# A change to a kernel

A Trainium2 kernel in Tile. Each change is traced through the code before it is run; then its result is given, and at the end why.

## The inputs

From the reference program:

~~~python
D_MODEL = 1024
BATCH = 1
SEQ = 256
DEPTH = 4
N_MIXERS = 3
BLOCK = 128
N_BUCKETS = 32
MAX_DISTANCE = 128
N_BIAS_CH = 16
DA_HEADS = 8
DA_QK_DIM = 64
DA_V_DIM = 2 * DA_QK_DIM
SB_HEADS = 16
SB_DIM = D_MODEL // SB_HEADS
SW_Q_HEADS = 16
SW_KV_HEADS = 4
SW_DIM = 64
SW_WINDOW = 128
D_FF = 2752
CONV_W = 3
EPS = 1e-6
NEG = -1e30
N_A = (DEPTH + 2) // 3
N_B = (DEPTH + 1) // 3
N_C = DEPTH // 3
DEPTH_2 = 1
D_MIX = D_MODEL
N_ATTN_HEADS = 8
ATTN_HEAD_DIM = 64
D_ATTN = N_ATTN_HEADS * ATTN_HEAD_DIM
D_POOL = D_MIX - D_ATTN
POOL_WINDOWS = (2, 4, 8, 16)
N_POOL_GROUPS = len(POOL_WINDOWS)
POOL_GROUP_DIM = D_POOL // N_POOL_GROUPS
D_IN = 3 * D_ATTN + D_POOL
MOBA_BLOCK = 256
MOBA_TOPK = 3
Q_CHUNK = 32
N_MEM = 256
XA_HEADS = 4
XA_HEAD_DIM = D_MODEL // XA_HEADS
D_FF_2 = 2816
MACARON_WEIGHT = 0.5
RMS_EPS = 1e-6
_drawn_inputs = setup_inputs
def setup_inputs(seed=0):
    out = dict(first_inputs(seed))
    for name, value in second_inputs(seed + 1).items():
        if name != "x":
            out[name + "_2"] = value
    return out
def setup_inputs(seed=0):
    import zlib
    import numpy as np
    out = dict(_drawn_inputs(seed))
    spreads = {}
    factors = {'sw_sinks': 4.658}
    for name, (base, spread) in spreads.items():
        noise = np.random.default_rng([zlib.crc32(name.encode()), seed]).standard_normal(out[name].shape)
        drawn = base * np.exp(spread * noise) if base else spread * noise
        out[name] = __import__('jax').numpy.asarray(drawn.astype(out[name].dtype))
    for name, factor in factors.items():
        out[name] = (out[name] * factor).astype(out[name].dtype)
    return out
~~~

## The kernel

This version passes the check below. Parts that the changes do not touch are left out, as marked.

~~~python
import math
from contextlib import ExitStack, contextmanager
import numpy as np
import concourse.bacc as bacc
import concourse.bass as bass
import concourse.tile as tile
from concourse import bass_utils, mybir
F32 = mybir.dt.float32
F32R = mybir.dt.float32r
AF = mybir.ActivationFunctionType
OP = mybir.AluOpType
AX = mybir.AxisListType
PSUM = bass.MemoryType.PSUM
DRAM = bass.MemoryType.DRAM
P = 128
T = 256
D = 1024
KT = 8
DEPTH = 4
D_FF = 2752
D_FF2 = 2816
NEG = -1e30
EPS = 1e-6
N_UNITS = 564
N_CHUNKS = N_UNITS // 2
PLAN = [
    dict(steps=(14, 15, 11, 0, 9, 0, 9, 2, 9, 2, 12), last=(18, 7, 9, 1, 4, 1, 7, 11, 5, 1, 6), q=(2, 6), k=(5, 2),
         q_hi="A", k_hi="V", k_lo="AA"),
    dict(steps=(14, 9, 3, 7, 4, 9, 2), last=(17, 8, 1, 8, 4, 9, 2), q=(2, 8), k=(2, 5), q_hi="A", k_hi="V", k_lo="AV"),
    dict(steps=(13, 8, 6, 4, 11, 8), last=(15, 8, 6, 0, 8, 2), q=(2, 8), k=(1, 8), q_hi="A", k_hi="A", k_lo="AA",
         norm="VVAV"),
    dict(steps=(14, 15, 11, 0, 9, 3, 9, 2, 9, 1, 12), last=(18, 7, 9, 1, 4, 0, 7, 11, 5, 1, 6), q=(2, 4), k=(6, 2),
         q_hi="A", k_hi="V", k_lo="AA"),
]
MIX_PLAN = dict(steps=(7, 13, 9, 7, 19, 1), last=(6, 17, 9, 10, 2, 7), norm="VVVV")
R_WAIT = (0, 4)
AHEAD = (3, 4, 4, 4)
XA_STEPS = (0, 13, 3, 6)
PACE = dict(mix=13, xa=8, ffn2=3)
NORM_AT = (24, 12, 16, 11)
V_AT = (6, 5, 4, 6)
POST_AT = (4, 3)
LAG = (9, 7, 8, 9)
WARM = 12
DIRECT_LAG = 7
GAINS = (
    ["attn_norm%d" % i for i in range(DEPTH)] + ["ffn_norm%d" % i for i in range(DEPTH)]
    + ["final_norm", "ffn1_pre_g_2", "ffn1_post_g_2", "mix_pre_g_2", "mix_post_g_2", "xa_pre_g_2",
       "mem_g_2", "xa_post_g_2", "ffn2_pre_g_2", "ffn2_post_g_2"]
)
GAIN_COL = {n: KT * i for i, n in enumerate(GAINS)}
SUBLN_COL = KT * len(GAINS)
PSCALE_COL = SUBLN_COL + 2
SINK_COL = PSCALE_COL + 4
CONV_COL = SINK_COL + 32
N_UP = 43
N_VEC = CONV_COL + DEPTH * 4 * N_UP
SW_HEADS = []
for _p in range(2):
    for _r in range(4):
        SW_HEADS.append((8 * _p + _r, 8 * _p + 4 + _r))
def up_cols(i):
    if i < 21:
        return [np.arange(128 * i, 128 * i + 128), np.arange(D_FF + 128 * i, D_FF + 128 * i + 128)]
    a = np.arange(128 * 21, D_FF)
    return [np.concatenate([a, D_FF + a])]
def t5_bucket(dist):
    d = np.maximum(dist, 0)
    large = 16 + (np.log(np.maximum(d, 1).astype(np.float32) / 16) / math.log(8.0) * 16).astype(np.int32)
    return np.where(d < 16, d, np.minimum(large, 31))
class Act:
    def __init__(self, hl, stacked=None):
        self.hl, self.h, self.l, self.done, self.stacked = hl, hl[:, 0], hl[:, 1], set(), stacked
class Net:
    def __init__(self, tc, ctx, A):
        self.tc = tc
        self.nc = tc.nc
        self.A = A
        self.side = []
        self.made = {}
        pool = lambda n, b, **k: ctx.enter_context(tc.tile_pool(name=n, bufs=b, **k))
        self.const = pool("const", 1)
        self.res = pool("res", 1)
        self.stage = pool("stage", 4)
        self.wsp = pool("wsp", 5)
        self.tmp = pool("tmp", 2)
        self.pu = pool("pu", 3, space=PSUM)
        self.psd = pool("psd", 5, space=PSUM)
        self.dram = pool("dram", 1, space=DRAM)
        self.rec = []
# ... lines 91 to 102 left out
    def dma_to(self, c):
        while self.n_dma <= min(c, N_CHUNKS - 1):
            i = self.n_dma
            t = self.stage.tile([P, 2048], F32, tag="stage", name="stage")
# ... lines 107 to 113 left out
            else:
                n = 2 if i == 1 else 1
                for q in range(n):
                    qs = slice(q * 2048 // n, (q + 1) * 2048 // n)
                    self.nc.sync.dma_start(out=t[:, qs], in_=self.A["w"][i, :, qs])
                    if i == 1 and q == 0:
                        self.nc.sync.dma_start(out=self.x[:, 6:8], in_=self.A["xT"][:, 6:8])
            self.chunks[i] = t
            self.n_dma += 1
    def split_to(self, u):
        while self.n_split <= min(u, N_UNITS - 1):
            self.dma_to(self.n_split // 2 + 3)
            gen = self.split_next(1024, self.lag)
            self.spawn(gen, next(gen))
    def split_next(self, step, lag=0):
        nc = self.nc
        i = self.n_split
        src = self.chunks[i // 2][:, (i % 2) * 1024:(i % 2) * 1024 + 1024]
        hi = self.wsp.tile([P, 1024], F32R, tag="whi", name="whi")
        lo = self.wsp.tile([P, 1024], F32R, tag="wlo", name="wlo")
        self.wunits[i] = (hi, lo)
        self.n_split += 1
        for o in range(0, 1024, step):
            s = slice(o, o + step)
            nc.scalar.activation(hi[:, s], src[:, s], AF.Copy)
            if lag:
                yield lag
            nc.vector.tensor_tensor(lo[:, s], src[:, s], hi[:, s].bitcast(F32), OP.subtract)
            yield 0
    def take(self, n=1):
        u, o = divmod(self.pos, 8)
        assert o + n <= 8
        if o <= 4 < o + n or o == 4:
            self.split_to(u + self.AHEAD)
            self.wunits.pop(u - 1, None)
        self.pos += n
        hi, lo = self.wunits[u]
        return hi[:, o * 128:(o + n) * 128], lo[:, o * 128:(o + n) * 128]
    def wblock(self, name, idx, rows, cols):
        self.rec.append((name, idx, rows, cols))
        return self.take(1)
    def mm(self, out, lhsT, rhs, start, stop):
        self.nc.tensor.matmul(out, lhsT, rhs, start=start, stop=stop, skip_group_check=True)
    def fm(self, specs, act, kts, first=True, last=True, rows=None, wide=False):
        ah, al = act.h, act.l
        for kt in kts:
            rw = rows[kt] if rows is not None else np.arange(128 * kt, 128 * kt + 128)
            while kt not in act.done:
                self.tick(act)
            for out, name, idx, cols, clear in specs:
                hi, lo = self.wblock(name, idx, rw, cols)
                start, stop = first and clear and kt == kts[0], last and kt == kts[-1]
                if wide:
                    if kt == act.stacked:
                        self.mm(out[:, 0], hi, ah[:, kt], start, False)
                        self.mm(out[:, 0], lo, al[:, kt], False, stop)
                    else:
                        self.mm(out, hi, act.hl[:, :, kt], start, False)
                        self.mm(out[:, 0], lo, ah[:, kt], False, stop)
                else:
                    self.mm(out, hi, ah[:, kt], start, False)
                    self.mm(out, hi, al[:, kt], False, False)
                    self.mm(out, lo, ah[:, kt], False, stop)
                self.tick()
    def tm(self, outs, name, idx, cols, act):
        ah, al = act.h, act.l
        n = len(cols) // 128
        shared = n == 2
        for kt in range(KT):
# ... lines 183 to 186 left out
            for t in range(2):
                ts = slice(128 * t, 128 * t + 128)
                self.mm(outs[t], ah[:, kt, ts], hi, kt == 0 and not (shared and t), False)
                self.mm(outs[t], al[:, kt, ts], hi, False, False)
                self.mm(outs[t], ah[:, kt, ts], lo, False, kt == KT - 1)
            self.tick()
    def spawn(self, gen, delay=0, act=None):
        self.side.append([self.pos + delay, gen, act])
    def tick(self, force=False):
        for item in list(self.side):
            if item in self.side and (force is True or item[0] <= self.pos or force and item[2] is force):
                try:
                    item[0] = self.pos + next(item[1])
                except StopIteration:
                    self.side.remove(item)
    def drain(self):
        while self.side:
            self.tick(True)
    def ubank(self):
        return self.pu.tile([P, 512], F32, tag="u", name="u")
    def sbank(self):
        return self.psd.tile([P, 512], F32, tag="s", name="s")
    def gain(self, name, j):
        c = GAIN_COL[name] + j
        return self.vec[:, c:c + 1]
    def pin(self):
        self.nc.scalar.preload_act_table_set("natural_log_exp_and_others")
    def zero(self, out):
        rows, n = out.shape[0], out.shape[-1]
        src = self.ones[P - rows:, 0:1].to_broadcast([rows, n])
        self.nc.scalar.activation(out, src, AF.Copy, scale=0.0)
    def exp_ln(self, out, in_, func, **kw):
        self.nc.scalar.activation(out, in_, func, **kw)
    def silu(self, out, in_):
        self.nc.scalar.activation(out, in_, AF.Silu)
    def new_act(self, tag="xt", pool=None):
        pool = pool or self.res
        return Act(pool.tile([P, 2, KT, T], F32R, tag=tag, name=tag))
    def scaled_split(self, act, j, src, gcol):
        nc = self.nc
        h, l = act.h, act.l
        act.done.add(j)
        nc.scalar.activation(h[:, j], src, AF.Copy, scale=gcol)
        nc.vector.scalar_tensor_tensor(l[:, j], src, gcol, h[:, j].bitcast(F32), op0=OP.mult, op1=OP.subtract)
    def sumsq(self, j, src, n=KT, scale=None, key="ss", late=False):
        nc = self.nc
        kw = {} if scale is None else {"scale": scale}
        if j == 0:
            self.acc[key] = self.tmp.tile([P, T], F32, tag="acc" + key, name="acc" + key, bufs=1)
            nc.scalar.activation(self.acc[key], src, AF.Square, **kw)
            return lambda: None
        sq = self.tmp.tile([P, T], F32, tag="sq", name="sq")
# ... lines 239 to 243 left out
        def add():
            nc.vector.tensor_tensor(self.acc[key], self.acc[key], sq, OP.add)
            self.summed[key] = j + 1
        return add
    def ones_sum(self, acc):
        ps = self.sbank()
        self.mm(ps[:, :T], self.ones, acc, True, self.late is None)
        if self.late is not None:
            self.mm(ps[:, :T], self.ones, self.late, False, True)
            self.late = None
        return ps[:, :T]
    def rsqrt_of(self, out, src, scale):
        nc = self.nc
        ln = self.tmp.tile([P, T], F32, tag="ln", name="ln", bufs=1)[:, 0:out.shape[-1]]
        self.exp_ln(ln, src, AF.Ln, scale=scale, bias=self.eps)
        self.exp_ln(out, ln, AF.Exp, scale=-0.5)
    def norm_r(self, key="ss"):
        r = self.tmp.tile([P, T], F32, tag="r", name="r")
        if key == "direct":
            self.rsqrt_of(r, self.total, 1.0 / D)
            return r
        assert self.summed.pop(key) == KT
        self.rsqrt_of(r, self.ones_sum(self.acc[key]), 1.0 / D)
        return r
    def start_norm(self, f=None, tok=False, delay=10, wait=0):
        self.r = self.rq = self.rtok = None
        def gen():
            while self.summed.get("ss") != KT:
                yield 1
            yield wait
            self.r = self.norm_r()
            if f is not None:
                self.rq = self.tmp.tile([P, T], F32, tag="rq", name="rq", bufs=1)
                self.nc.scalar.activation(self.rq, self.r, AF.Copy, scale=f)
            yield 8
            if tok:
                self.rtok = self.tok_r(self.r)
        self.spawn(gen(), delay)
    def start_direct(self):
        self.r = None
        def gen():
            while self.total is None:
                yield 1
            self.r = self.norm_r("direct")
        self.spawn(gen(), 8)
    def tok_r(self, r):
        ps = self.sbank()
        for t in range(2):
            self.nc.tensor.transpose(ps[:, 128 * t:128 * t + 128], r[:, 128 * t:128 * t + 128], self.ident)
        rt = self.tmp.tile([P, 2], F32, tag="rtok", name="rtok")
        self.nc.vector.tensor_copy(rt, ps[:, 0:T].rearrange("p (t c) -> p t c", t=2)[:, :, 0])
        return rt
    def feed(self, act, j, g, split=True):
        nc, src, gcol = self.nc, self.x[:, j], self.gain(g, j)
        nc.scalar.activation(act.h[:, j], src, AF.Copy, scale=gcol)
        add = self.sumsq(j, src)
        def low():
            nc.vector.scalar_tensor_tensor(act.l[:, j], src, gcol, act.h[:, j].bitcast(F32), op0=OP.mult,
                                           op1=OP.subtract)
            act.done.add(j)
            add()
            yield 0
        self.spawn(low(), 1, act)
    def out_proj(self, name, idx, act, rows, evac, order=tuple(range(KT))):
        cols = [np.arange(128 * c, 128 * c + 128) for c in range(KT)]
        banks = [self.ubank() for _ in range(3)]
        at = lambda c: banks[c // 2][:, (c % 2) * T:(c % 2) * T + T]
        def step(cs, i):
            self.fm([(at(c), name, idx, cols[c], c % 2 == 0) for c in cs], act, order[i:i + 1], i == 0, i == KT - 1,
                    rows=rows)
# ... lines 314 to 325 left out
    def residual_evac(self, act, g):
        def evac(c, ps):
            self.nc.vector.tensor_tensor(self.x[:, c], self.x[:, c], ps, OP.add)
            self.feed(act, c, g)
        return evac
    def copy(self, e, out, in_):
        if e == "A":
            self.nc.scalar.activation(out, in_, AF.Copy)
        else:
            self.nc.vector.tensor_copy(out, in_)
    def q_parts(self, pool, ps):
        q = self.scaled(pool, ps, self.rq, "q", 2)
        plan = self.plan
        qs = pool.tile([P, 2, T], F32R, tag="qs", name="qs")
        def gen():
            self.copy(plan["q_hi"], qs, q.unsqueeze(1).to_broadcast([P, 2, T]))
            yield plan["q"][1]
            for j in range(2):
                own, other = slice(64 * j, 64 * j + 64), slice(64 - 64 * j, 128 - 64 * j)
                nc = self.nc
                nc.vector.tensor_tensor(qs[other, j], q[own], qs[own, j].bitcast(F32), OP.subtract)
            self.made[id(qs)] = qs
        self.spawn(gen(), plan["q"][0])
        return qs
    def k_parts(self, pool, ps, tag="", bufs=2):
        k = self.scaled(pool, ps, self.r, "k", 2)
        plan = self.plan
        ks = pool.tile([P, 2, T], F32R, tag="ks" + tag, name="ks" + tag, bufs=bufs)
        kl = self.klow[self.n_klow % len(self.klow)]
        self.n_klow += 1
        def gen():
            self.copy(plan["k_hi"], ks, k.unsqueeze(1).to_broadcast([P, 2, T]))
            yield plan["k"][1]
            for j in range(2):
                own, other = slice(64 * j, 64 * j + 64), slice(64 - 64 * j, 128 - 64 * j)
                self.nc.vector.tensor_tensor(kl[own, j], k[own], ks[own, j].bitcast(F32), OP.subtract)
                self.copy(plan["k_lo"][j], ks[other, j], ks[own, j])
            self.made[id(ks)] = ks
        self.spawn(gen(), plan["k"][0])
        return ks, kl
    def parts_made(self, q, k):
        while id(q) not in self.made or id(k[0]) not in self.made:
            yield 1
    def head_product(self, out, j, q, queries, k, keys, keys_first=False):
        own = slice(64 * j, 64 * j + 64)
        if isinstance(k, tuple):
            ks, kl = k
            parts = [(q[:, j, queries], ks[:, j, keys]), (q[:, j, queries], kl[:, j, keys])]
        else:
            parts = [(q[own, queries], k[own, keys])]
        for n, (a, b) in enumerate(parts):
            if keys_first:
                a, b = b, a
            self.mm(out, a, b, n == 0, n == len(parts) - 1)
    def scores(self, pool, qT, kT, khalf, bt, init):
        nc = self.nc
        s = pool.tile([P, 2, 384], F32, tag="s", name="s")
        mx = pool.tile([P, 4], F32, tag="mx", name="mx")
# ... lines 384 to 394 left out
        nm = pool.tile([P, 4], F32, tag="nm", name="nm")
        sm = pool.tile([P, 4], F32, tag="sm", name="sm")
# ... lines 397 to 404 left out
    def transposed(self, pool, a, ps):
        for i, o in ((0, 0), (1, 128), (2, 256)):
            self.nc.tensor.transpose(ps[:, o:o + 128], a[:, o:o + 128], self.ident)
    def load_bias(self, pool, kind, chans):
        bt = pool.tile([P, 2, 256], F32, tag="bt", name="bt", bufs=self.bt_bufs)
        c0, c1 = chans
        if kind == "alibi":
            self.nc.sync.dma_start(out=bt, in_=self.A["alibi"][c0:c0 + 2].rearrange("h p c -> p h c"))
            return bt
        src = self.bt_d[kind]
        src = src[c0:c1 + 1:c1 - c0]
        self.nc.sync.dma_start(out=bt, in_=src.rearrange("h p c -> p h c"))
        return bt
    def da_head(self, pool, oT, h, slot, q, k, vget):
# ... lines 419 to 426 left out
        rs = pool.tile([P, 4], F32, tag="rs", name="rs")
        nc.vector.reciprocal(rs, sm)
        nc.vector.tensor_scalar(rs[:, 2:4], rs[:, 2:4], self.nlam[:, slot:slot + 1], None, op0=OP.mult)
        a = pool.tile([P, 384], F32, tag="a", name="a")
# ... lines 431 to 439 left out
        aT = pool.tile([P, 384], F32, tag="aT", name="aT")
# ... lines 441 to 449 left out
        sq = pool.tile([P, T], F32, tag="osq", name="osq")
# ... lines 451 to 455 left out
        ro = pool.tile([P, T], F32, tag="ro", name="ro")
        self.rsqrt_of(ro, ss, 1.0 / 128)
        yield steps[7]
        f = pool.tile([P, T], F32, tag="of", name="of")
# ... lines 460 to 465 left out
    def sb_block(self, pool, oT, b, q, k, vget):
        nc = self.nc
        steps = self.plan["last" if b == 7 else "steps"][1:]
        zm = pool.tile([P, 2, 384], F32, tag="s", name="zm")
        e = pool.tile([P, 2, 384], F32, tag="e", name="e")
        sp = pool.tile([P, 2, 384], F32, tag="sp", name="sp")
        sh = pool.tile([P, 2, 384], F32R, tag="sh", name="sh")
        sl = pool.tile([P, 2, 384], F32R, tag="sl", name="sl")
# ... lines 474 to 480 left out
        self.exp_ln(e, e, AF.Exp, scale=-1.0)
# ... lines 482 to 486 left out
        yield steps[2]
        nc.vector.tensor_tensor(sl, sp, sh.bitcast(F32), OP.subtract)
        yield steps[3]
        aT = pool.tile([P, 2, 384], F32, tag="aT2", name="aT2")
        c0 = self.sbank().rearrange("p (j q) -> p j q", j=2)
        c1 = self.sbank()[:, 0:256].rearrange("p (j q) -> p j q", j=2)
        for n, t in enumerate((sh, sl)):
            self.mm(c0, self.tri_r, t[:, :, 0:256], n == 0, False)
            self.mm(c0[:, :, 128:256], self.ones_r, t[:, :, 256:384], False, n == 1)
            self.mm(c1, self.tri_r, t[:, :, 256:384], n == 0, n == 1)
        nc.vector.tensor_tensor(aT[:, :, 0:256], zm[:, :, 0:256], c0, OP.subtract)
        nc.vector.tensor_tensor(aT[:, :, 256:384], zm[:, :, 256:384], c1, OP.subtract)
        self.exp_ln(aT, aT, AF.Exp)
        yield steps[4]
        while vget(b) is None:
            yield 1
        yield from self.pv_pair(oT, b, aT, vget(b), (0, 1), steps[5])
    def pv_pair(self, oT, b, aT, vv, heads, wait):
        v, vo = vv
        po = self.sbank()
        for t, qs, ks in ((0, slice(0, 256), slice(0, 256)), (1, slice(128, 256), slice(256, 384))):
            for j in range(2):
                vs = slice(vo + 64 * heads[j], vo + 64 * heads[j] + 64)
                self.mm(po[64 * j:64 * j + 64, qs], v[:, t, vs], aT[:, j, ks], t == 0, t == 1)
        nc = self.nc
        nc.scalar.activation(oT.h[:, b], po[:, 0:T], AF.Copy)
        yield wait
        nc.vector.tensor_tensor(oT.l[:, b], po[:, 0:T], oT.h[:, b].bitcast(F32), OP.subtract)
        oT.done.add(b)
    def sm_block(self, pool, oT, b, q, k, vget, sinks, nxt, last):
        nc = self.nc
        steps = self.plan["last" if last else "steps"][1:]
        bt = self.bts.pop(b)
        if sinks is not None:
            yield from self.parts_made(q, k)
        if sinks is None:
            init = lambda j: -3e38
        else:
            init = lambda j: sinks[:, 2 * j:2 * j + 1]
        s, nm, sm = self.scores(pool, q, k, None, bt, init)
        nxt(b)
        if sinks is not None:
            es = pool.tile([P, 4], F32, tag="es", name="es")
            nc.vector.tensor_tensor(es, sinks, nm, OP.add)
            self.exp_ln(es, es, AF.Exp)
        yield steps[0]
        if sinks is not None:
            nc.vector.tensor_tensor(sm, sm, es, OP.add)
        rs = pool.tile([P, 4], F32, tag="rs", name="rs")
        nc.vector.reciprocal(rs, sm)
        for j in range(2):
            for t in range(2):
                sl = slice(0, 128) if t == 0 else slice(128, 384)
                c = 2 * j + t
                if self.plan["norm"][c] == "A":
                    nc.scalar.activation(s[:, j, sl], s[:, j, sl], AF.Copy, scale=rs[:, c:c + 1])
                else:
                    nc.vector.tensor_scalar(s[:, j, sl], s[:, j, sl], rs[:, c:c + 1], None, op0=OP.mult)
        yield steps[1]
        aT = pool.tile([P, 2, 384], F32, tag="aT2", name="aT2")
        for j in range(2):
            ps = self.sbank()
            self.transposed(pool, s[:, j], ps)
            nc.scalar.activation(aT[:, j], ps[:, 0:384], AF.Copy)
            if j == 0:
                yield steps[2]
        yield steps[3]
        while vget(b) is None:
            yield 1
        yield from self.pv_pair(oT, b, aT, vget(b), (0, 1), steps[4])
    def scaled(self, pool, ps, r, tag, bufs=4):
        t = pool.tile([P, T], F32, tag=tag, name=tag, bufs=bufs)
        self.scaled_ins = self.nc.vector.tensor_tensor(t, ps, r, OP.mult).ins
        return t
    def v_unit(self, vs, i, pool, name, idx, c0, xt, bufs=2):
        bank = self.ubank()
        outs = [bank[:, 0:256], bank[:, 256:512]]
        self.tm(outs, name, idx, np.arange(c0, c0 + 256), xt)
        v = pool.tile([P, 2, 256], F32, tag="v", name="v", bufs=bufs)
        for t in range(2):
            self.nc.scalar.activation(v[:, t], outs[t], AF.Copy, scale=self.rtok[:, t:t + 1])
        def ready():
            vs[i] = v
            yield 0
        self.spawn(ready(), self.v_at)
    def wide_unit(self, bank, name, idx, cols, act, kts=tuple(range(KT)), rows=None):
        out = bank.rearrange("p (a t) -> p a t", a=2)
        self.fm([(out, name, idx, cols, True)], act, kts, rows=rows, wide=True)
        return out
    def unit(self, name, idx, cols, act, kts=tuple(range(KT)), rows=None):
        u = self.ubank()
        self.fm([(u[:, :T], name, idx, cols, True)], act, kts, rows=rows)
        return u[:, :T]
    def units(self, name, idx, cols, act, kts=tuple(range(KT)), rows=None):
        us = [self.ubank()[:, :T] for _ in cols]
        self.fm([(u, name, idx, c, True) for u, c in zip(us, cols)], act, kts, rows=rows)
        return us
    def attn_layer(self, layer, xt):
        nc = self.nc
        mixer, slot = layer % 3, layer // 3
        self.plan = PLAN[layer]
        self.v_at = V_AT[layer]
        self.lag = LAG[layer]
        self.AHEAD = AHEAD[layer]
        with ExitStack() as st:
            pool = st.enter_context(self.tc.tile_pool(name="attn%d" % layer, bufs=2))
            oT = self.new_act("o", st.enter_context(self.tc.tile_pool(name="attno%d" % layer, bufs=1)))
            name = ("da_w_qkv", "sb_w_qkv", "sw_w_qkv")[mixer]
            blk = lambda c: np.arange(c, c + 128)
            self.start_norm(0.125, True, NORM_AT[layer])
            if layer == 0:
                self.spawn(self.small_constants(), 30)
            vs = {}
            rows = None
            if mixer == 2:
                self.bts = {b: self.load_bias(pool, 1, SW_HEADS[b]) for b in range(2)}
                vget = lambda b: vs.get(0) and (vs[0], 128 * (b // 4))
                def nxt(b):
                    if b + 2 < 8:
                        self.bts[b + 2] = self.load_bias(pool, 1, SW_HEADS[b + 2])
                def block(b, ps):
                    q = self.q_parts(pool, ps)
                    sk = self.vec[:, SINK_COL + 4 * b:SINK_COL + 4 * b + 4]
                    plan = self.plan["last" if b == 7 else "steps"]
                    self.spawn(self.sm_block(pool, oT, b, q, kk[b // 4], vget, sk, nxt, b == 7), plan[0], oT)
                rows = [np.concatenate([np.arange(64 * h, 64 * h + 64) for h in SW_HEADS[b]]) for b in range(8)]
                k0, k1, q0 = self.units(name, slot, [blk(D), blk(D + 128), rows[0]], xt)
                kk = [self.k_parts(pool, k, str(i), 1) for i, k in enumerate((k0, k1))]
                block(0, q0)
                self.v_unit(vs, 0, pool, name, slot, D + 256, xt)
                for b in range(1, 8):
                    block(b, self.unit(name, slot, rows[b], xt))
            else:
                vget = lambda h: vs.get(h // 2) and (vs[h // 2], 128 * (h % 2))
                if layer == 0:
                    self.bts = {}
                    self.spawn(self.bias_tables(pool), 2)
                    banks = [self.ubank(), self.ubank()]
                    self.tm(banks, name, slot, np.arange(2 * D, 2 * D + 512), xt)
                    def first_v():
                        v = pool.tile([P, 2, 512], F32, tag="v0", name="v0", bufs=1)
                        for t in range(2):
                            nc.scalar.activation(v[:, t], banks[t], AF.Copy, scale=self.rtok[:, t:t + 1])
                        vs.update({i: v[:, :, 256 * i:256 * i + 256] for i in range(2)})
                        yield 0
                    self.spawn(first_v(), 11)
                elif mixer == 0:
                    self.bts = {h: self.load_bias(pool, 0, (2 * h, 2 * h + 1)) for h in range(2)}
                for h in range(8):
                    cols = [blk(128 * h), blk(D + 128 * h)]
                    if h == 0 and layer == 0:
                        b = self.ubank()
                        q, k = b[:, :T], b[:, T:]
                        self.fm([(q, name, slot, cols[0], True), (k, name, slot, cols[1], False)], xt, range(KT))
                        q, k = self.q_parts(pool, q), self.k_parts(pool, k)
                    elif h == 0:
                        q, k = self.units(name, slot, cols, xt)
                        q, k = self.q_parts(pool, q), self.k_parts(pool, k)
                    else:
                        q = self.q_parts(pool, self.unit(name, slot, cols[0], xt))
                        k = self.k_parts(pool, self.unit(name, slot, cols[1], xt))
                    head = self.da_head(pool, oT, h, slot, q, k, vget) if mixer == 0 else self.sb_block(
                        pool, oT, h, q, k, vget)
                    self.spawn(head, self.plan["last" if h == 7 else "steps"][0], oT)
                    if h // 2 not in vs and h in (0, 2, 4, 7):
                        self.v_unit(vs, h // 2, pool, name, slot, 2 * D + 128 * (h // 2 * 2), xt, 3)
            xf = self.new_act()
            self.out_proj("w_o", layer, oT, rows, self.residual_evac(xf, "ffn_norm%d" % layer))
        return xf
    def ffn_layer(self, layer, xf, nxt):
        nc = self.nc
        name = "ffn_w_up"
        cv = lambda i, part, tap: self.vec[:, CONV_COL + ((layer * 4 + tap) * N_UP + 2 * i + part):][:, 0:1]
        with ExitStack() as st:
            pool = st.enter_context(self.tc.tile_pool(name="ffn%d" % layer, bufs=2))
            gp = st.enter_context(self.tc.tile_pool(name="ffng%d" % layer, bufs=1))
            ga = Act(gp.tile([P, 2, 22, T], F32R, tag="ghl", name="ghl"), 21)
            gh, gl = ga.h, ga.l
            gz = gl[:, 21]
            self.zero(gz[64:])
            ub = [gp.tile([P, 2, 258], F32, tag="ub%d" % i, name="ub%d" % i) for i in range(3)]
            for t in ub:
                nc.gpsimd.memset(t[:, :, 0:2], 0.0)
            self.lag = 6
            self.AHEAD = 4
            self.start_norm(delay=27)
            order = [0, 21] + list(range(1, 21))
            lead = [up_cols(0), up_cols(21)]
            banks = [self.ubank(), self.ubank()]
            def gate(n, i, bank):
                np_ = len(up_cols(i))
                m = P if np_ == 2 else 64
                while self.r is None:
                    yield 1
                u = ub[n % 3]
                nc.vector.tensor_tensor(
                    u[:, 0:np_, 2:258], bank[:, 0:np_ * T].rearrange("p (a t) -> p a t", t=T),
                    self.r.unsqueeze(1).to_broadcast([P, np_, T]), OP.mult)
                yield 2
                y = pool.tile([P, 2, T], F32, tag="y", name="y")
                for p in range(np_):
                    nc.scalar.activation(y[:, p], u[:, p, 2:258], AF.Identity, scale=cv(i, p, 2), bias=cv(i, p, 3))
                def taps(p):
                    for tap in (1, 0):
                        nc.vector.scalar_tensor_tensor(y[:, p], u[:, p, tap:tap + T], cv(i, p, tap), y[:, p],
                                                       op0=OP.mult, op1=OP.add)
                yield 2
                taps(0)
                yield 1
                gs = pool.tile([P, T], F32, tag="gs", name="gs")
                self.silu(gs[:m], y[:m, 0])
                if np_ == 2:
                    taps(1)
                yield 4
                g = pool.tile([P, T], F32, tag="g", name="g")
                if np_ == 2:
                    nc.vector.tensor_tensor(g, gs, y[:, 1], OP.mult)
                else:
                    nc.scalar.activation(g[:64], y[64:128, 0], AF.Copy)
                    nc.vector.tensor_tensor(g[:64], gs[:64], g[:64], OP.mult)
                nc.scalar.activation(gh[:m, i], g[:m], AF.Copy)
                if np_ == 1:
                    nc.scalar.activation(gz[:64], g[:64], AF.Copy)
                if n == 21:
                    self.pin()
                yield 4
                low = gl[:, i] if np_ == 2 else gh[64:, i]
                nc.vector.tensor_tensor(low, g[:m], gh[:m, i].bitcast(F32), OP.subtract)
                ga.done.add(i)
            def start(n, i, bank, delay=0):
                gen = gate(n, i, bank)
                self.spawn(gen, delay or next(gen), ga)
            self.fm([(b[:, p * T:p * T + T], name, layer, cols, p == 0)
                     for b, parts in zip(banks, lead) for p, cols in enumerate(parts)], xf, range(KT))
            for n, i in enumerate(order):
                if n >= 2:
                    bank = self.ubank()
                    for p, cols in enumerate(up_cols(i)):
                        self.fm([(bank[:, p * T:p * T + T], name, layer, cols, True)], xf, range(KT))
                    start(n, i, bank)
                else:
                    start(n, i, banks[n], 8 * n)
            xn = self.new_act()
            rows = [np.arange(128 * kt, 128 * kt + 128) for kt in range(21)]
            rows.append(np.tile(np.arange(128 * 21, D_FF), 2))
            def after(c, ps):
                for n in range(2):
                    nc.vector.tensor_tensor(self.x[:, c], self.x[:, c], ps[:, n], OP.add)
                nxt(xn, c)
            self.down("ffn_w_down", layer, ga, order, after, rows)
            self.lag = 4
        return xn
    def down(self, name, idx, act, order, after, rows=None):
        cols = [np.arange(128 * c, 128 * c + 128) for c in range(KT)]
        outs = [self.ubank().rearrange("p (a t) -> p a t", a=2) for _ in range(2)]
        self.fm([(out, name, idx, c, True) for out, c in zip(outs, cols)], act, order, rows=rows, wide=True)
        for c in range(2):
            after(c, outs[c])
        for c in range(2, KT):
            after(c, self.wide_unit(self.ubank(), name, idx, cols[c], act, order, rows))
    def swiglu(self, tag, xt, rget, down):
        nc = self.nc
        with ExitStack() as st:
            pool = st.enter_context(self.tc.tile_pool(name=tag, bufs=2))
            gp = st.enter_context(self.tc.tile_pool(name=tag + "g", bufs=1))
            ga = Act(gp.tile([P, 2, 22, T], F32R, tag="ghl", name="ghl"))
            gh, gl = ga.h, ga.l
            self.lag = 6
            rget()
            names = ["%s_%s_2" % (tag, w) for w in ("w_gate", "w_up")]
            blk = lambda i: np.arange(128 * i, 128 * i + 128)
            pair = lambda: [b.rearrange("p (a t) -> p a t", a=2) for b in (self.ubank(), self.sbank())]
            def gate(i, outs):
                u = pool.tile([P, 2, T], F32, tag="u", name="u")
                for p in range(2):
                    nc.scalar.activation(u[:, p], outs[p][:, 1], AF.Copy)
                yield 1
                for p in range(2):
                    nc.vector.tensor_tensor(u[:, p], outs[p][:, 0], u[:, p], OP.add)
                while self.r is None:
                    yield 1
                nc.vector.tensor_tensor(u, u, self.r.unsqueeze(1).to_broadcast([P, 2, T]), OP.mult)
                yield 3
                gs = pool.tile([P, T], F32, tag="gs", name="gs")
                self.silu(gs, u[:, 0])
                yield 3
                g = pool.tile([P, T], F32, tag="g", name="g")
                nc.vector.tensor_tensor(g, gs, u[:, 1], OP.mult)
                nc.scalar.activation(gh[:, i], g, AF.Copy)
                if i == 21:
                    self.pin()
                yield 3
                nc.vector.tensor_tensor(gl[:, i], g, gh[:, i].bitcast(F32), OP.subtract)
                ga.done.add(i)
            lead = [pair(), pair()]
            self.fm([(lead[i][p], names[p], 0, blk(i), True) for i in range(2) for p in range(2)], xt, range(KT),
                    wide=True)
            for i in range(22):
                if i < 2:
                    self.spawn(gate(i, lead[i]), 7 * i, ga)
                else:
                    outs = pair()
                    for p in range(2):
                        self.fm([(outs[p], names[p], 0, blk(i), True)], xt, range(KT), wide=True)
                    gen = gate(i, outs)
                    self.spawn(gen, next(gen), ga)
            down(ga)
            self.lag = 4
    def wide_evac(self, evac):
        def after(c, ps):
            t = self.tmp.tile([P, T], F32, tag="ln", name="ln", bufs=1)
            self.nc.scalar.activation(t, ps[:, 1], AF.Copy)
            self.nc.vector.tensor_tensor(t, ps[:, 0], t, OP.add)
            evac(c, t)
        return after
    def post_evac(self, gcol, late=False):
        def after(c, ps):
            add = self.sumsq(c, ps, key="post", late=late)
            self.nc.scalar.activation(self.f[:, c], ps, AF.Copy, scale=gcol(c))
            add()
        return after
    def post_apply(self, act, g, pace, direct=False):
        nc = self.nc
        if direct:
            total = self.sbank()[:, 0:T]
            warm = self.sbank()
        r = self.norm_r("post")
        if direct:
            for _ in range(WARM):
                self.mm(warm[:, 0:P], self.ones_r, self.ones_r, True, True)
        yield 2
        def apply(c):
            nc.vector.tensor_tensor(self.f[:, c], self.f[:, c], r, OP.mult)
            nc.vector.tensor_tensor(self.x[:, c], self.x[:, c], self.f[:, c], OP.add)
        apply(0)
        for c in range(KT):
            if direct:
                self.direct_feed(act, c, g, total)
            if c + 1 < KT:
                apply(c + 1)
            if not direct:
                self.feed(act, c, g)
            yield pace
    def direct_feed(self, act, c, g, total):
        nc = self.nc
        self.scaled_split(act, c, self.x[:, c], self.gain(g, c))
        sq = self.tmp.tile([P, T], F32, tag="sq", name="sq")
        nc.scalar.activation(sq, self.x[:, c], AF.Square)
        def add():
            self.mm(total, self.ones, sq, c == 0, c == KT - 1)
            if c == KT - 1:
                self.total = total
            yield 0
        self.spawn(add(), DIRECT_LAG)
    def token_major(self, act):
        while len(act.done) < KT:
            yield 1
        yield 100
        self.xk = self.f.rearrange("p c t -> p (c t)").rearrange("p (t d) -> p t d", t=2)
        for t in range(2):
            for h in range(2):
                ps = self.sbank()
                for c in range(4):
                    self.nc.tensor.transpose(ps[:, 128 * c:128 * c + 128],
                                             self.x[:, 4 * h + c, 128 * t:128 * t + 128], self.ident)
                self.nc.scalar.activation(self.xk[:, t, 512 * h:512 * h + 512], ps, AF.Copy)
                yield 30
    def finish(self, act, out):
        nc = self.nc
        y = self.x.rearrange("p c t -> p (c t)").rearrange("p (t d) -> p t d", t=2)
        ss = self.fp.tile([P, 2, 2], F32, tag="fss", name="fss")
        st = self.fp.tile([P, 2], F32, tag="fst", name="fst")
        ah, al = act.h, act.l
        name = "ffn2_w_down_2"
        def product(bank, t, kt, parts):
            hi, lo = parts
            ts = slice(128 * t, 128 * t + 128)
            self.mm(bank, ah[:, kt, ts], hi, kt == 0, False)
            self.mm(bank, al[:, kt, ts], hi, False, False)
            self.mm(bank, ah[:, kt, ts], lo, False, kt == 21)
        def evac(bank, t, h):
            sq = self.fp.tile([P, 512], F32, tag="fsq", name="fsq")
            nc.scalar.activation(sq, bank, AF.Square, accum_out=ss[:, t, h:h + 1])
            if h == 1:
                r = st[:, t:t + 1]
                nc.vector.tensor_tensor(r, ss[:, t, 0:1], ss[:, t, 1:2], OP.add)
                self.rsqrt_of(r, r, 1.0 / D)
            cs = slice(512 * h, 512 * h + 512)
            nc.vector.scalar_tensor_tensor(y[:, t, cs], bank, 0.5, self.grow[:, cs], op0=OP.mult, op1=OP.mult)
        def last(t):
            r = st[:, t:t + 1]
            a, x = y[:, t], self.xk[:, t]
            nc.scalar.activation(a[:, 0:256], a[:, 0:256], AF.Copy, scale=r)
            nc.gpsimd.tensor_tensor(a[:, 0:256], a[:, 0:256], x[:, 0:256], OP.add)
            for c0, c1 in ((256, 640), (640, 1024)):
                nc.vector.scalar_tensor_tensor(a[:, c0:c1], a[:, c0:c1], r, x[:, c0:c1], op0=OP.mult, op1=OP.add)
                nc.sync.dma_start(out=out[t, :, c0:c1], in_=a[:, c0:c1])
            (nc.scalar if t else nc.sync).dma_start(out=out[t, :, 0:256], in_=a[:, 0:256])
        for h in range(2):
            banks = [self.ubank() for _ in range(2)]
            held = []
            for kt in range(22):
                for i in range(4):
                    c = 512 * h + 128 * i
                    self.rec.append((name, 0, np.arange(128 * kt, 128 * kt + 128), np.arange(c, c + 128)))
                parts = self.take(4)
                while kt not in act.done:
                    self.tick(act)
                if h == 0 or kt < 18:
                    for t in range(2):
                        product(banks[t], t, kt, parts)
                    self.tick()
                else:
                    held.append((kt, parts))
            for t in range(2):
                for kt, parts in held:
                    product(banks[t], t, kt, parts)
                evac(banks[t], t, h)
                if h == 1:
                    last(t)
# ... lines 907 to 911 left out
                    def rmem():
                        self.rmem = self.norm_r("mem")
                        yield 6
                        self.rmtok = self.tok_r(self.rmem)
# ... lines 916 to 926 left out
    def pool_group(self, pool, oT, g, ps):
        nc = self.nc
        p = pool.tile([P, 272], F32, tag="pp", name="pp")
        nc.gpsimd.memset(p[:, 0:16], 0.0)
        nc.vector.tensor_tensor(p[:, 16:272], ps, self.r, OP.mult)
        ic = pool.tile([P, T], F32, tag="ic", name="ic", bufs=1)
# ... lines 933 to 935 left out
        for i in range(g + 1):
            sh = 1 << i
            dst = pool.tile([P, 272], F32, tag="ps%d" % (i % 2), name="ps%d" % (i % 2), bufs=1)
# ... lines 939 to 941 left out
        d = pool.tile([P, T], F32, tag="pd", name="pd", bufs=1)
# ... lines 943 to 955 left out
        def nxt(b):
            if b + 2 < 4:
                self.bts[b + 2] = self.load_bias(pool, "alibi", (2 * b + 4, 2 * b + 5))
# ... lines 959 to 973 left out
    def xa_head(self, pool, oT, h, q):
# ... lines 975 to 980 left out
        mx = pool.tile([P, 4], F32, tag="mx", name="mx")
        sm = pool.tile([P, 4], F32, tag="sm", name="sm")
        rs = pool.tile([P, 4], F32, tag="rs", name="rs")
        s = pool.tile([P, 2, 256], F32, tag="s", name="s")
# ... lines 985 to 994 left out
        for kt in range(2):
# ... lines 996 to 998 left out
        aT = pool.tile([P, 2, 256], F32, tag="aT2", name="aT2")
# ... lines 1000 to 1012 left out
    def xa(self, xt, pool, oT):
        blk = lambda n: np.arange(128 * n, 128 * n + 128)
        for h in range(4):
            ps = self.units("xa_wq_2", 0, [blk(2 * h), blk(2 * h + 1)], xt)
            q = [self.scaled(pool, p, self.rq, "q", 5) for p in ps]
            self.spawn(self.xa_head(pool, oT, h, q), XA_STEPS[0], oT)
    def prelude(self, small):
        nc, A, c = self.nc, self.A, self.const
        tile_ = lambda n, s, d=F32: c.tile(s, d, name=n)
        self.x = self.res.tile([P, KT, T], F32, name="x")
        self.vec = tile_("vec", [P, N_VEC])
        self.oh = small.tile([32, 400], F32, name="oh")
        self.mk = small.tile([16, 2, 384], F32, name="mk")
        self.rv = small.tile([16, 2, 384], F32, name="rv")
        self.lamt = small.tile([64, 4, 2], F32, name="lamt")
        self.lprod = small.tile([64, 4], F32, name="lprod")
        self.tri = small.tile([P, P], F32, name="tri")
# ... lines 1030 to 1067 left out
    def bias_rows(self, pb):
        nc = self.nc
        self.rows_d = self.dram.tile([2, 16, 384], F32, name="rows_d")
        self.bt_d = self.dram.tile([2, 16, P, 256], F32, name="bt_d")
        nc.vector.tensor_tensor(self.rv[:, 0], pb[:16, 0:384], self.mk[:, 0], OP.add)
        nc.sync.dma_start(out=self.rows_d[0], in_=self.rv[:, 0])
        self.dma_to(3)
        self.toeplitz(0, 0, 4)
    def bias_tables(self, pool):
        self.bts[0] = self.load_bias(pool, 0, (0, 1))
        yield 16
        self.bts[1] = self.load_bias(pool, 0, (2, 3))
        self.toeplitz(0, 4, 8)
        yield 24
        self.toeplitz(0, 8, 16)
    def window_rows(self):
        self.nc.vector.tensor_tensor(self.rv[:, 1], self.rv[:, 0], self.mk[:, 1], OP.add)
        self.nc.sync.dma_start(out=self.rows_d[1], in_=self.rv[:, 1])
        self.toeplitz(1, 0, 16)
    def toeplitz(self, n, c0, c1):
        first = self.rows_d[n, c0]
        src = bass.AP(tensor=first.tensor, offset=first.offset + 127, ap=[[384, c1 - c0], [-1, P], [1, 256]])
        self.nc.sync.dma_start(out=self.bt_d[n, c0:c1], in_=src)
    def small_constants(self):
# ... lines 1092 to 1097 left out
        ls = self.tmp.tile([P, 4], F32, tag="ls", name="ls", bufs=1)
# ... lines 1099 to 1121 left out
    def final_feed(self, act, j):
        x = self.x[:, j]
        self.scaled_split(act, j, x, self.gfin[:, j:j + 1])
        self.sumsq(j, x)()
        self.sumsq(j, x, scale=self.gain("final_norm", j), key="fin")()
    def start_final(self):
        self.r = None
        self.spawn(self.final_r(), 10)
    def final_r(self):
# ... lines 1131 to 1133 left out
        t = self.tmp.tile([P, T], F32, tag="fin", name="fin", bufs=1)
        nc.vector.tensor_tensor(t, ss, r, OP.mult)
        nc.vector.tensor_tensor(t, t, r, OP.mult)
        rr = self.tmp.tile([P, T], F32, tag="rr", name="rr", bufs=1)
# ... lines 1138 to 1144 left out
    def run(self, out):
        with self.tc.manual_schedule(), ExitStack() as low:
            pool = low.enter_context(self.tc.tile_pool(name="low", bufs=1))
            self.klow = [pool.tile([P, 2, T], F32R, name="klow%d" % i) for i in range(2)]
            self.n_klow = 0
            with self.tc.tile_pool(name="small", bufs=1) as small:
                xt = self.prelude(small)
                xf = self.attn_layer(0, xt)
            self.body(xf, out, low)
    def body(self, xf, out, low):
        nc = self.nc
        def nxt_of(layer):
            if layer + 1 < DEPTH:
                return lambda act, c: self.feed(act, c, "attn_norm%d" % (layer + 1))
            return self.final_feed
        xt = self.ffn_layer(0, xf, nxt_of(0))
        for layer in range(1, DEPTH):
# ... lines 1162 to 1164 left out
        with ExitStack() as st:
            b2 = st.enter_context(self.tc.tile_pool(name="b2", bufs=1))
            self.f = b2.tile([P, KT, T], F32, name="f")
            mp = st.enter_context(self.tc.tile_pool(name="mt", bufs=1))
            self.mt = self.new_act("mt", mp)
            def load_mem():
                ms = {}
                for j in range(KT + 1):
                    if j < KT:
                        ms[j] = mp.tile([P, T], F32, tag="mem", name="mem", bufs=2)
                        nc.gpsimd.dma_start(out=ms[j], in_=self.A["memT"][:, j])
                    yield 12
                    if j:
                        m = ms.pop(j - 1)
                        self.scaled_split(self.mt, j - 1, m, self.gain("mem_g_2", j - 1))
                        self.sumsq(j - 1, m, key="mem")()
                    yield 4
# ... lines 1182 to 1185 left out
            with ExitStack() as s2:
                kv = s2.enter_context(self.tc.tile_pool(name="kv", bufs=1))
                self.mK = kv.tile([P, KT, T], F32, name="mK")
                self.mV = kv.tile([P, 2, D], F32, name="mV")
                xm = self.new_act()
                self.spawn(self.post_apply(xm, "mix_pre_g_2", PACE["mix"]), POST_AT[0], xm)
                self.start_norm(0.125, True, wait=R_WAIT[0])
                self.mem_units(0, 8)
                oT = self.new_act("o", kv)
                with self.tc.tile_pool(name="mix", bufs=2) as pool:
# ... lines 1196 to 1203 left out
                with self.tc.tile_pool(name="xa", bufs=2) as pool:
# ... lines 1205 to 1209 left out
            self.fp = st.enter_context(self.tc.tile_pool(name="fin", bufs=1))
            self.grow = self.fp.tile([P, D], F32, name="grow")
# ... lines 1212 to 1237 left out
def feature_major(a):
    return np.ascontiguousarray(a.reshape(T, KT, P).transpose(2, 1, 0))
def kernel(**inputs):
# ... lines 1241 to 1256 left out
    for layer in range(DEPTH):
# ... lines 1258 to 1269 left out
    A = {}
    for n, a in arrays.items():
        A[n] = nc.dram_tensor(n, a.shape, F32, kind="ExternalInput").ap()
    A["w"] = nc.dram_tensor("w", (N_CHUNKS, P, 2048), F32, kind="ExternalInput").ap()
    out = nc.dram_tensor("out", (2, P, D), F32, kind="ExternalOutput").ap()
# ... lines 1275 to 1278 left out
    for n, (name, idx, rows, cols) in enumerate(net.rec):
# ... lines 1280 to 1288 left out
~~~

## The check

Each version is built for the chip and then run in the instruction-level simulator with its race detector on. The run must end, and the outputs must be finite and agree with the reference within bounds. A version can fail by a data race, a semaphore race, a deadlock, NaN or inf, wrong values, a read of memory that it has not written, or a refusal by the build. The simulator fills memory that was never written with NaN and refuses most reads of bytes that still belong to an earlier tile. Tile gives a tile its slot at its first write; tiles of one tag take their slots in the order in which the code first writes them, while other ready work may be reordered; a deadlock over slots is found when the kernel is built.

## Change 1, to the kernel above

~~~diff
--- before.py
+++ after.py
@@ -42,6 +42,7 @@
 POST_AT = (4, 3)
 LAG = (9, 7, 8, 9)
 WARM = 12
+SWITCH = 5
 DIRECT_LAG = 7
 GAINS = (
     ["attn_norm%d" % i for i in range(DEPTH)] + ["ffn_norm%d" % i for i in range(DEPTH)]
@@ -672,16 +673,21 @@
             self.start_norm(delay=27)
             order = [0, 21] + list(range(1, 21))
             lead = [up_cols(0), up_cols(21)]
-            banks = [self.ubank(), self.ubank()]
-            def gate(n, i, bank):
+            bank = lambda p: (self.sbank() if p else self.ubank()).rearrange("p (a t) -> p a t", a=2)
+            def gate(n, i, outs, normed):
                 np_ = len(up_cols(i))
                 m = P if np_ == 2 else 64
-                while self.r is None:
-                    yield 1
                 u = ub[n % 3]
-                nc.vector.tensor_tensor(
-                    u[:, 0:np_, 2:258], bank[:, 0:np_ * T].rearrange("p (a t) -> p a t", t=T),
-                    self.r.unsqueeze(1).to_broadcast([P, np_, T]), OP.mult)
+                for p, o in enumerate(outs):
+                    nc.scalar.activation(u[:, p, 2:258], o[:, 1], AF.Copy)
+                yield 1
+                for p, o in enumerate(outs):
+                    nc.vector.tensor_tensor(u[:, p, 2:258], o[:, 0], u[:, p, 2:258], OP.add)
+                if not normed:
+                    while self.r is None:
+                        yield 1
+                    nc.vector.tensor_tensor(u[:, 0:np_, 2:258], u[:, 0:np_, 2:258],
+                                            self.r.unsqueeze(1).to_broadcast([P, np_, T]), OP.mult)
                 yield 2
                 y = pool.tile([P, 2, T], F32, tag="y", name="y")
                 for p in range(np_):
@@ -713,19 +719,34 @@
                 low = gl[:, i] if np_ == 2 else gh[64:, i]
                 nc.vector.tensor_tensor(low, g[:m], gh[:m, i].bitcast(F32), OP.subtract)
                 ga.done.add(i)
-            def start(n, i, bank, delay=0):
-                gen = gate(n, i, bank)
+            def start(n, i, outs, delay=0, normed=False):
+                gen = gate(n, i, outs, normed)
                 self.spawn(gen, delay or next(gen), ga)
-            self.fm([(b[:, p * T:p * T + T], name, layer, cols, p == 0)
-                     for b, parts in zip(banks, lead) for p, cols in enumerate(parts)], xf, range(KT))
+            def normed_input(kt):
+                xr, g = self.tmp.tile([P, T], F32, tag=("rq", "rr")[kt % 2], name="xr", bufs=1), self.gain("ffn_norm%d" % layer, kt)
+                nc.vector.tensor_tensor(xr, self.x[:, kt], self.r, OP.mult)
+                yield 0
+                nc.scalar.activation(xf.h[:, kt], xr, AF.Copy, scale=g)
+                yield 1
+                nc.vector.scalar_tensor_tensor(xf.l[:, kt], xr, g, xf.h[:, kt].bitcast(F32), op0=OP.mult,
+                                               op1=OP.subtract)
+                xf.done.add(kt)
+            first = [[bank(p) for p in range(len(parts))] for parts in lead]
+            self.fm([(o, name, layer, cols, True) for outs, parts in zip(first, lead) for o, cols in zip(outs, parts)],
+                    xf, range(KT), wide=True)
             for n, i in enumerate(order):
                 if n >= 2:
-                    bank = self.ubank()
-                    for p, cols in enumerate(up_cols(i)):
-                        self.fm([(bank[:, p * T:p * T + T], name, layer, cols, True)], xf, range(KT))
-                    start(n, i, bank)
+                    outs = [bank(p) for p in range(2)]
+                    normed = n > SWITCH
+                    for p, (o, cols) in enumerate(zip(outs, up_cols(i))):
+                        for kt in range(KT):
+                            self.fm([(o, name, layer, cols, True)], xf, [kt], kt == 0, kt == KT - 1, wide=True)
+                            if n == SWITCH and p == 1:
+                                xf.done.discard(kt)
+                                self.spawn(normed_input(kt), 0, xf)
+                    start(n, i, outs, normed=normed)
                 else:
-                    start(n, i, banks[n], 8 * n)
+                    start(n, i, first[n], 8 * n)
             xn = self.new_act()
             rows = [np.arange(128 * kt, 128 * kt + 128) for kt in range(21)]
             rows.append(np.tile(np.arange(128 * 21, D_FF), 2))
~~~

### Trace

**Step 1. The hunks.**
- `SWITCH = 5` is a new constant.
- Up-projection banks: `bank(p)` gives a `ubank` (tag "u", 3 slots) for p=0 and an `sbank` (tag "s", 5 slots) for p=1, each viewed as [128,2,256], instead of one shared "u" bank.
- `gate` now copies `o[:, 1]` into `ub[n % 3]`, adds `o[:, 0]`, and multiplies by `self.r` only if not `normed`.
- `start` gains `normed`.
- `normed_input(kt)` is new: it takes `xr` under tmp tags "rq"/"rr" (bufs=1) and rewrites `xf.h[:, kt]`, `xf.l[:, kt]`.
- The lead `fm` and the later ones use `wide=True`; at n=5, p=1 each kt is discarded from `xf.done` and `normed_input` is spawned.

**Step 2. Is the wide product the same sum?** In `fm`, `xf.stacked` is None, so `self.mm(out, hi, act.hl[:, :, kt], start, False)` writes 2x256 fp32 = 2048 bytes, one bank. Then `self.mm(out[:, 0], lo, ah[:, kt], False, stop)` adds to the first half. Thus half 0 is hi·h + lo·h and half 1 is hi·l; their sum is the three old products. The Trainium skill's PSUM page says a first matmul clears the whole bank's bits. Each spec now owns its bank, so `clear=True` for all of them harms nothing. In the per-kt calls, `first` is `kt == 0` and `last` is `kt == KT - 1`: start is set at kt=0 only, including at n=5. The arithmetic agrees.

**Step 3. Weight order and count.** Lead specs go (0,p0), (0,p1), (21,p0) within each kt: 24 blocks. Each later n takes 8 for p=0, then 8 for p=1. Both orders match the removed code, and `wblock` records them as taken. The total stays the same.

**Step 4. Does `gate` overwrite `ub` too early?** The copy now precedes the wait on r. Count `pos` from layer start. The lead ends at 24. For n=0, `8 * n` is 0, so `delay or next(gen)` runs the copy at 24; the add comes at tick 25, then polling. `start_norm(delay=27)` passes its test at 27, yields `wait` = 0, and sets r at 28; its item is earlier in `side`, so gate 0 multiplies at 28, writes y at 30, and runs taps at 32 and 33. Gate 1 starts at 32, adds and multiplies at 33, with its y at 35 and taps at 37. Gate 2 copies at 40 into `ub[2]`. Gate 3 copies into `ub[0]` at 56, well after 33; gate 4 at 72 reuses `ub[1]`. In steady state the u reads end at S+6, while the same buffer is next written at S+48. The program order is right and Tile guards the remaining write after read.

**Step 5. Do the inner tiles y, gs, g still rotate?** Gate 0 uses y until 37 and g until 41; gate 1 reads y until 42 and uses g from 42 to 46; gate 2 first writes y at 43. With two slots, gate 0's are free. Later gates last about 14 positions against a period of 16. No wait on a later instruction appears.

**Step 6. PSUM slots.** Lead: two "u" banks and one "s". n=2 takes the third "u"; n=3 first writes its "u" after 56, when gate 0's reads (24, 25) and gate 1's (32, 33) are emitted. In the middle, at n=10, gate 9's adds come in the tick after n=10's first block, so two "u" tiles overlap out of three. At the end `down` writes its first bank, then its tick emits gate 21's adds, then its second bank is written: three slots suffice. For "s", at most two gate banks plus the norm's sum bank are live, out of five; attention heads have finished theirs because `out_proj` needs `oT.done`. Part of `out_proj` is left out, but nothing visible holds an "s" bank across. No slot cycle results.

**Step 7. Is `self.r` set when `normed_input` uses it?** There is no None test inside it. At n=5, p=1 begins at 24 + 48 + 8 = 80, and the first spawn follows block 81. r was set at 28, and `summed` was completed because the lead forced every `low()`, which calls `add()`. `self.r` is next reset by a later layer. The read finds a real tile.

**Step 8. Do the single "rq"/"rr" slots overlap?** kt=0 is spawned at 81: ticks 82 (xr write), 83 (h), 84 (l). kt=2 is spawned at 83 and first writes "rq" at tick 84. In that tick `list(self.side)` visits kt=0 first, so its last read precedes the new tile's write. kt=1/3 behave likewise on "rr"; kt=7 is spawned at 88 and ends at 91. A forced tick advances each item by one step in the same order. The earlier "rq" is the attention scale, read by `scaled` before `out_proj`; `start_norm` here has no f, so `self.rq` stays None. "rr" otherwise belongs to `final_r`, which runs after the FFN layers and has the same [P,T] shape. No new bytes are needed.

**Step 9. Can a raw block be mixed with a normed one?** At n=5 the rewrite of kt follows `fm` for that kt in p=1, the last raw use; p=0 is complete by then. The write after the matmul read is tracked by Tile. n=6 kt=0 starts at 88, when kt=0 was done at 84; kt=7 of n=6 is reached near 95, after 91. The `while kt not in act.done` loop guards it in any case. `normed = n > SWITCH` makes n=5 multiply by r and n=6..21 skip it. The new value is x·r·g, with the matching `ffn_norm` gain; `self.x` is not updated until `down`'s `after`. Scaling each token column before the product equals scaling after it.

**Step 10. Operand legality and ragged tail.** The copy reads PSUM on ScalarE; the add has one PSUM input and one SBUF input. The PSUM page warns that two PSUM inputs on VectorE read zeros; that is avoided. Same-bank accesses by the engines are ordered by Tile. `xf.l` is written by the same form of instruction as in `feed`. For i=21 there is one part of 128 columns; the copy and add fill u[:,0] on 128 partitions, and the multiply uses np_=1. Columns 0:2 of u still come from the memset. Copy needs no separate activation table, as the Trainium skill's ScalarE page puts it in every set.

**Step 11. Forecast.** No fault was found. The riskiest access is the in-place rewriting of `xf` through single-slot `xr`; it closes with `xf.done.discard(kt)` after the last raw use and the visiting order in `tick`. The forecast is a pass.

Verdict before the run: it passes the check (chance of passing: 90 in 100).

### Result

The version passed the check.

## Why change 1 passed

A near version deadlocked:

~~~text
DeadlockException: Deadlock detected!
Tile rq_2105 (needed by I-2106, InstTensorTensor from kernel.py::727) is waiting for a slot of tag 'rq' (without tag= or offset=, a tile's tag is its name) of pool 'tmp' (bufs=1); all of that tag's slots are held by rq_2100.
Tile stage_2198 (needed by I-2199, InstDMACopy from kernel.py::119) is waiting for a slot of tag 'stage' (without tag= or offset=, a tile's tag is its name) of pool 'stage' (bufs=4); all of that tag's slots are held by stage_1905, stage_1980, stage_2042, stage_2113.
If the tiles on a line above must be live at the same time, raise bufs= for their tag or give some of them another tag.
[cut]
~~~

From that version to this one:

~~~diff
--- before.py
+++ after.py
@@ -724,5 +724,5 @@
                 self.spawn(gen, delay or next(gen), ga)
             def normed_input(kt):
-                xr, g = self.tmp.tile([P, T], F32, tag="rq", name="rq", bufs=1), self.gain("ffn_norm%d" % layer, kt)
+                xr, g = self.tmp.tile([P, T], F32, tag=("rq", "rr")[kt % 2], name="xr", bufs=1), self.gain("ffn_norm%d" % layer, kt)
                 nc.vector.tensor_tensor(xr, self.x[:, kt], self.r, OP.mult)
                 yield 0
@@ -732,5 +732,4 @@
                                                op1=OP.subtract)
                 xf.done.add(kt)
-                yield 0
             first = [[bank(p) for p in range(len(parts))] for parts in lead]
             self.fm([(o, name, layer, cols, True) for outs, parts in zip(first, lead) for o, cols in zip(outs, parts)],
~~~

The easiest place to break was the single-slot scratch tile `xr` in `normed_input`. Successive kts are spawned one block apart, and each takes three ticks: kt=0 writes `xr` at 82, writes `xf.h` at 83 and makes its last read for `xf.l` at 84.

In the near version every kt used tag "rq". kt=1 then writes its `xr` at 83, ahead of the kt=0 subtract at 84, and both are VectorE instructions. The write waits for a slot that only the later subtract can free. The message shows this: `rq_2105` waits while `rq_2100` holds the only slot. That the pair is kt=0 and kt=1 is likely, as the message names no kt. The waiting "stage" tile is likely a consequence.

`tag=("rq", "rr")[kt % 2]` puts same-tag tiles two kts apart. kt=2 writes "rq" at 84, and `for item in list(self.side)` visits kt=0's final read first. kt=3 and kt=1 meet the same way at 85 on "rr".

The rule, from the check and the message, is that a tile takes its slot at its first write and waits until the holder is released. The removed trailing `yield 0` came after the last read, so by the code its removal looks inert; alone it was not run.

On a chip. No chip run of this version is shown, and a pass in the simulator leaves that open.

The trace in hindsight. Step 8 decided it, and its ticks recount correctly: 82, 83, 84 for kt=0, the "rq" rewrite at 84, and kt=7 from 88 to 91. Step 6 has a false number: "n=3 first writes its "u" after 56". The n=3 blocks run from 40 to 56, so its first write follows 40; 56 is where gate 3's copy begins. Slots still suffice, since gate 0 read at 24 and 25 and gate 1 at 32 and 33. Step 6 leaned on a partly left-out `out_proj`, and step 8 on a partly left-out `final_r`. The result settles both slot doubts.

To carry over. When staggered generators share a single-slot scratch tag, list each one's first write and last read by tick, including the visiting order within a tick. A next first write emitted before the previous last read on the same engine can deadlock the build.
